# A change to a kernel

A Trainium2 kernel in Tile. Each change is traced through the code before it is run; then its result is given, and at the end why.

## The inputs

From the reference program:

~~~python
D_MODEL = 1024
BATCH = 1
SEQ = 256
DEPTH = 1
HEAD_DIM = 64
N_HEADS_FOX = 8
N_HEADS_DIL = 8
D_FOX = N_HEADS_FOX * HEAD_DIM
D_DIL = N_HEADS_DIL * HEAD_DIM
D_MIX = D_FOX + D_DIL
D_PROJ = 3 * D_FOX + 3 * D_DIL + N_HEADS_FOX
DIL_PATTERNS = ((128, 1), (512, 4), (2048, 16))
BLOCK = 128
ROPE_THETA = 10000.0
N_GROUPS = 4
EXPERTS_PER_GROUP = 8
N_EXPERTS = N_GROUPS * EXPERTS_PER_GROUP
TOP_K_INNER = 2
D_EXPERT = 512
EPS = 1e-6
NEG = -1e30
FORGET_BIAS_INIT = 3.0
DEPTH_2 = 2
GRID_W = 64
CTX_LEN = 256
N_DIFF_HEADS = 6
DIFF_HEAD_DIM = 64
DIFF_V_DIM = 2 * DIFF_HEAD_DIM
N_FOURIER_GROUPS = 4
FOURIER_GROUP_DIM = 64
ATTN_QK_W = N_DIFF_HEADS * 2 * DIFF_HEAD_DIM
ATTN_V_W = N_DIFF_HEADS * DIFF_V_DIM
FOURIER_W = N_FOURIER_GROUPS * FOURIER_GROUP_DIM
EVEN_IN_W = 2 * ATTN_QK_W + ATTN_V_W + FOURIER_W
EVEN_MIX_W = ATTN_V_W + FOURIER_W
CONV_K = 3
N_EXPERTS_2 = 16
EC_CAPACITY_FACTOR = 2
D_EXPERT_2 = 1024
ROPE_BASE = 10000.0
Q_BLOCK = 128
N_ODD = DEPTH_2 // 2
def setup_inputs(seed=0):
    out = dict(first_inputs(seed))
    for name, value in second_inputs(seed + 1).items():
        if name != "x":
            out[name + "_2"] = value
    return out
def setup_inputs(seed=0):
    import zlib
    import numpy as np
    out = dict(_drawn_inputs(seed))
    spreads = {}
    factors = {'q_norm_fox': 4.823,
     'k_norm_fox': 3.163,
     'q_norm_dil': 2.936,
     'k_norm_dil': 3.381,
     'out_norm_fox': 2.724,
     'out_norm_dil': 3.616,
     'b_router_group': 8.0,
     'b_router_expert': 4.656,
     'norm_mix_2': 5.848,
     'norm_ffn_2': 6.842,
     'attn_q_norm_2': 8.0,
     'attn_k_norm_2': 8.0,
     'lam_q1_2': 3.204,
     'lam_k1_2': 3.01,
     'lam_q2_2': 4.155,
     'lam_k2_2': 3.607,
     'attn_subln_2': 8.0}
    for name, (base, spread) in spreads.items():
        noise = np.random.default_rng([zlib.crc32(name.encode()), seed]).standard_normal(out[name].shape)
        drawn = base * np.exp(spread * noise) if base else spread * noise
        out[name] = __import__('jax').numpy.asarray(drawn.astype(out[name].dtype))
    for name, factor in factors.items():
        out[name] = (out[name] * factor).astype(out[name].dtype)
    return out
~~~

## The kernel

This version passes the check below. Parts that the changes do not touch are left out, as marked.

~~~python
import math
from contextlib import ExitStack
import numpy as np
import concourse.bass as bass
import concourse.tile as tile
from concourse import mybir
from concourse._compat import with_exitstack
F32 = mybir.dt.float32
I32 = mybir.dt.int32
F32R = mybir.dt.float32r
BF16 = mybir.dt.bfloat16
AF = mybir.ActivationFunctionType
# ... lines 13 to 18 left out
RING = 6
RING2 = 2
CTX = (13, 15, 17, 18, 21, 22, 25, 26)
class Pack:
    def __init__(self):
        self.at, self.parts, self.n = {}, [], 0
    def add(self, name, a):
        a = np.asarray(a).reshape(128, -1)
        self.at[name] = (self.n, self.n + a.shape[1])
        self.parts.append(a)
        self.n += a.shape[1]
# ... lines 30 to 109 left out
BIG = ["x", "w_in", "w_out", "w_gate", "w_up", "w_down", "ctx_2", "ada_w_2", "attn_w_in_2", "attn_w_out_2",
       "conv_w_in_2", "conv_w_out_2", "moe_w_gate_2", "moe_w_up_2", "moe_w_down_2"]
def flow(units):
    live = []
    for u in units:
        next(u, None)
        live = [g for g in live if not next(g, True)]
        live.append(u)
    while live:
        live = [g for g in live if not next(g, True)]
def chain(units):
    last = iter(())
    for product, finish in units:
        next(product, None)
        for _ in last:
            pass
        for _ in product:
# ... lines 127 to 129 left out
    for _ in last:
        pass
class Stream:
# ... lines 133 to 135 left out
    def add(self, key, *srcs):
        self.plan.append((key, srcs))
# ... lines 138 to 140 left out
    def pump(self, upto=None):
        while self.at < (upto or len(self.plan)):
# ... lines 143 to 152 left out
            for src in srcs:
                n = math.prod(src.shape[1:])
                v = t[:, a:a + n]
                if len(srcs) > 1 and src.shape[1] == 8:
                    v = t.rearrange("p (a b) -> p a b", a=8)[:, :, a // 8:(a + n) // 8]
                elif len(src.shape) == 4:
                    v = v.rearrange("p (a b c) -> p a b c", a=src.shape[1], b=src.shape[2])
                else:
                    v = v.rearrange("p (a b) -> p a b", a=src.shape[1])
# ... lines 162 to 164 left out
    def take(self, key, a=8):
        return self.tiles[key].rearrange("p (a b) -> p a b", a=a)
    def done(self, *keys):
# ... lines 168 to 171 left out
class Net:
    def __init__(self, ctx, tc, I, packs, out, dbg=None):
        self.packs = packs
        self.ctx, self.tc, self.nc, self.I, self.out = ctx, tc, tc.nc, I, out
# ... lines 176 to 207 left out
    def rstd(self, ms, shape, more=None):
        nc, sm = self.nc, self.sm
        r = sm.tile(shape, F32, tag="rs_r", name="rs_r")
# ... lines 211 to 214 left out
        nc.gpsimd.tensor_tensor(r, r, self.mhalf.to_broadcast(shape), op=ALU.pow)
        return r
    def norm_T(self, src, xh, dst, G, SH, ps, tag, bufs, chunks=(0, 1)):
# ... lines 218 to 250 left out
    def staged(self, src, wk):
        t = [wk.tile([128, 512], F32R, tag=f"w{n}", name=f"w{n}", bufs=3) for n in "hl"]
        v = t
        if len(src.shape) == 3:
            v = [x.rearrange("p (a b) -> p a b", a=src.shape[1]) for x in t]
# ... lines 256 to 261 left out
    def product(self, w, lhs, nk, outs, wk, every):
        for k in range(nk):
            p = self.staged(w(k), wk)
            self.three(outs, [lhs(k, c) for c in range(2)], [p, p], k == 0, k == nk - 1)
            if (k + 1) % every == 0 and k + 1 < nk:
                yield
# ... lines 268 to 311 left out
    def plan(self):
        I, add = self.I, self.st.add
        def ada(l, v):
            src = I["ada_w_2"][l].rearrange("(p k) f -> p k f", k=8)
            for hf in range(2):
                f0 = v * 1024 + hf * 512
                add(("ada", l, v, hf), src[:, :, f0:f0 + 512])
        def out(name, w):
            w = w.rearrange("(k p) d -> p k d", p=128)
            for i in range(2):
                add((name, i), w[:, 4 * i:4 * i + 4, :])
        win = I["w_in"][0].rearrange("(p k) f -> p k f", k=8)
        def in1(col):
            w = win[:, :, col:col + 512]
            add(("in1", col), *((w[:, 0:4], w[:, 4:8]) if col == 512 else (w,)))
        for col in (512, 0, 1024):
            in1(col)
        ada(0, 0)
        in1(2048)
        ada(0, 1)
        in1(1536)
        in1(2560)
        out("out1", I["w_out"][0])
        ada(0, 2)
        ada(0, 3)
        win2 = I["attn_w_in_2"][0].rearrange("(p k) f -> p k f", k=8)
        for e in range(32):
            add(("g", 0, e), I["w_gate"][0, e].rearrange("(p k) f -> p k f", k=8))
            add(("u", 0, e), I["w_up"][0, e].rearrange("(p k) f -> p k f", k=8))
            add(("d", 0, e), I["w_down"][0, e].rearrange("(n p c) d -> p n c d", n=2, c=2))
            i = CTX.index(e) // 2 - 1 if e in CTX and CTX.index(e) % 2 == 0 else -1
            if i >= 0:
                add(("ctx", i), win2[:, :, 768 + 512 * i:1280 + 512 * i])
        ada(0, 4)
# ... lines 346 to 354 stand in the diff
        win3 = I["conv_w_in_2"][0].rearrange("(p k) f -> p k f", k=8)
        for q in range(2):
            for n in (1, 2, 0):
                f0 = n * 1024 + q * 512
                add(("in3", n, q), win3[:, :, f0:f0 + 512])
            ada(1, 3 + q)
        out("out3", I["conv_w_out_2"][0])
        ada(1, 5)
        self.plan_moe2(1)
    def plan_moe2(self, l):
        I = self.I
        for e in range(16):
            for n, name in (("g", "moe_w_gate_2"), ("u", "moe_w_up_2")):
                w = I[name][l, e].rearrange("(p k) f -> p k f", k=8)
# ... lines 369 to 376 stand in the diff
        self.sm = ctx.enter_context(tc.tile_pool(name="sm", bufs=3))
        self.st = Stream(nc, ctx.enter_context(tc.tile_pool(name="ring", bufs=RING)), RING)
        self.plan()
        x = self.x = cp.tile([128, 2, 1024], F32, name="x")
        self.new_xh()
        kp = cp.tile([128, self.packs["p"].n], F32, name="kp")
        nc.sync.dma_start(x[:, 0], I["x"][0, 0:128])
        nc.sync.dma_start(kp[:, 0:136], I["k_p"][:, 0:136])
        nc.sync.dma_start(x[:, 1], I["x"][0, 128:256])
        P = self.P = self.packed("p", kp)
        self.kp = kp
        self.ident, self.tris, self.ones = P("ident"), P("tris"), P("ones")
        self.mod = {}
        self.cnt16 = cp.tile([128, 2, 128], BF16, name="cnt16")
        self.mhalf = cp.tile([128, 1], F32, name="mhalf")
        nc.gpsimd.memset(self.mhalf, -0.5)
        self.iota32 = cp.tile([128, 32], F32, name="iota32")
        nc.gpsimd.iota(self.iota32, pattern=[[1, 32]], base=-1000, channel_multiplier=0,
                       allow_small_or_imprecise_dtypes=True)
        self.iota4 = cp.tile([128, 4, 32], F32, name="iota4")
        nc.gpsimd.iota(self.iota4, pattern=[[0, 4], [1, 32]], base=-1000, channel_multiplier=0,
# ... lines 398 to 414 left out
    def ada(self, *a):
        for _ in self.ada_unit(*a):
            pass
    def ada_unit(self, l, v, wk, ps, tag, ptag, on_pe, bufs=2, wait=0, pbufs=2, row=None):
# ... lines 419 to 423 left out
        for hf in range(2):
            w = self.st.take(("ada", l, v, hf))
            r = row[:, hf * 512:hf * 512 + 512]
# ... lines 427 to 437 left out
            self.st.done(("ada", l, v, hf))
        for _ in range(1 + wait):
            yield
# ... lines 441 to 467 left out
    def gate_rows(self, l, v, g, ps, tag, bufs=2):
# ... lines 469 to 478 left out
    def add_gated(self, b, gate, c, hf):
        nc = self.nc
        xs = self.x[:, c, hf * 512:hf * 512 + 512]
        nc.vector.tensor_tensor(b, b, gate[:, hf * 512:hf * 512 + 512], op=ALU.mult)
        nc.vector.tensor_tensor(xs, b, xs, op=ALU.add)
    def mixer1(self):
        nc, tc, I = self.nc, self.tc, self.I
        with ExitStack() as cx:
# ... lines 487 to 492 left out
            st = self.st
            st.pump(1)
            nc.sync.dma_start(ka, I["k_a"])
            st.pump(2)
            nc.sync.dma_start(self.kp[:, 136:], I["k_p"][:, 136:])
            nc.sync.dma_start(kb, I["k_b"])
            st.pump()
# ... lines 500 to 510 left out
            self.norm_T(lambda c: self.x[:, c, :], lambda c: self.xh[:, c], tuple(hT), self.P("g_mix"), None, ps, "pj", 4)
# ... lines 512 to 536 left out
            def banks():
                return [ps.tile([128, 512], F32, tag="pj", name="pj_ps", bufs=4) for _ in range(2)]
            def product(col, b, every):
                w = st.take(("in1", col))
                yield from self.product(lambda k: w[:, k, :], self.columns(hT), 8, b, wk, every)
                st.done(("in1", col))
            def fox_post(col, b):
# ... lines 544 to 553 left out
                yield
                dst = fqT if q else fkT
                for c in range(2):
                    for hq in range(2):
                        t = ps.tile([128, 4, 128], F32, tag="tp", name="ext_ps")
# ... lines 559 to 565 left out
            def dil_post(col, b, wait=0):
# ... lines 567 to 571 left out
                for _ in range(1 + wait):
                    yield
                for c in range(2):
                    t = ps.tile([128, 4, 128], F32, tag="tp", name="dil_ps")
# ... lines 576 to 584 left out
            def value_post(col, b):
                for c in range(2):
                    self.evac((vf if col == 1024 else vd)[:, c, :], b[c])
                yield
            def unit(col, post, every, *a):
                b = banks()
                yield from product(col, b, every)
                yield from post(col, b, *a)
            def pair(col, post, every=8):
                b = banks()
                return product(col, b, every), post(col, b)
# ... lines 596 to 598 left out
            def head(h, wait=1):
                j, dil = h // 2, h >= 8
                qT, kT = (dqT[:, h - 8, :], dkT[:, j - 4, :]) if dil else (fqT[:, h, :], fkT[:, h, :])
                v, mask = (vd, lncnt) if dil else (vf, causal)
                v = v[:, :, h % 8 * 64:h % 8 * 64 + 64]
                sc = ps.tile([128, 512], F32, tag="pj", name="sc_ps", bufs=4)[:, 0:384]
                nc.tensor.matmul(sc[:, 0:256], qT[:, 128:256], kT, start=True, stop=True)
                nc.tensor.matmul(sc[:, 256:384], qT[:, 0:128], kT[:, 0:128], start=True, stop=True)
                s = wk.tile([128, 384], F32, tag="s", name="s", bufs=3)
                nm = sm.tile([128, 2], F32, tag="nm", name="nm")
                l = sm.tile([128, 2], F32, tag="l", name="l")
                for i, (a, b) in enumerate(((0, 256), (256, 384))):
                    nc.vector.tensor_tensor_reduce(out=s[:, a:b], in0=sc[:, a:b], in1=mask[:, a:b], scale=-1.0,
                                                   scalar=3e38, op0=ALU.add, op1=ALU.min, accum_out=nm[:, i:i + 1])
                    nc.scalar.activation(s[:, a:b], s[:, a:b], AF.Exp, bias=nm[:, i:i + 1], scale=-1.0,
                                         accum_out=l[:, i:i + 1])
                nc.vector.reciprocal(l, l)
                for i, (a, b) in enumerate(((0, 256), (256, 384))):
                    nc.vector.tensor_scalar(s[:, a:b], s[:, a:b], l[:, i:i + 1], None, op0=ALU.mult)
                for _ in range(wait):
                    yield
                t = ps.tile([128, 384], F32, tag="tp", name="pT_ps")
                for i, a in enumerate((256, 0, 128)):
                    nc.tensor.transpose(t[:, i * 128:i * 128 + 128], s[:, a:a + 128], self.ident)
                pT = wk.tile([128, 384], F32, tag="pT", name="pT", bufs=1)
                self.evac(pT, t)
                yield
                o = av[h % 2 * 64:h % 2 * 64 + 64, :]
                nc.tensor.matmul(o, v[:, 0, :], pT[:, 0:256], start=True, stop=False)
                nc.tensor.matmul(o[:, 128:256], v[:, 1, :], pT[:, 256:384], start=False, stop=True)
                if h % 2:
                    hi, lo = (t[:, j % 4, :] for t in oT[j // 4])
                    nc.scalar.activation(hi, av, AF.Copy, scale=gout[:, j:j + 1])
                    nc.vector.scalar_tensor_tensor(lo, av, gout[:, j:j + 1], hi.bitcast(F32), op0=ALU.mult,
                                                   op1=ALU.subtract)
# ... lines 634 to 639 stand in the diff
            def ada(v):
                return self.ada_unit(0, v, wk, ps, "pj", "tp", True, 4)
            rs = {}
            def out(g, hf, every):
                w = st.take(("out1", g), 4)
                b = banks()
                yield from self.product(lambda k: w[:, k, hf * 512:hf * 512 + 512], self.columns(oT[g]), 4, b, wk, every)
                if g not in rs:
                    ss = sm.tile([128, 2], F32, name="oss")
                    nc.vector.tensor_reduce(out=ss, in_=oss[:, :, g, :], axis=AX.X, op=ALU.add)
                    rs[g] = self.rstd(ss, [128, 2])
                for c in range(2):
                    xs = self.x[:, c, hf * 512:hf * 512 + 512]
                    nc.vector.scalar_tensor_tensor(xs, b[c], rs[g][:, c:c + 1], xs, op0=ALU.mult, op1=ALU.add)
                if hf:
                    st.done(("out1", g))
            none = lambda: iter(())
            chain([pair(512, fox_post), pair(0, fox_post, 4), pair(1024, value_post, 4)])
            self.conditions()
            rt = self.rope_tables(c1, wk, cos, sin, (K("gdq"), K("gdk")), 1, "rt")
            lam_init = 0.8 - 0.6 * math.exp(-0.3 * 0)
            a0 = self.packs["a"].at["lam_q1_2"][0]
            lp = wk.tile([128, 2, 64], F32, tag="s", name="lp", bufs=3)
            nc.gpsimd.tensor_tensor(lp.rearrange("p a d -> p (a d)"), ka[:, a0:a0 + 128], ka[:, a0 + 128:a0 + 256],
                                    op=ALU.mult)
            le = sm.tile([128, 2], F32, name="le")
            nc.vector.tensor_reduce(out=le, in_=lp, axis=AX.X, op=ALU.add)
            nc.scalar.activation(le, le, AF.Exp)
            self.nlam = self.cp.tile([128, 1], F32, name="nlam")
            nc.vector.tensor_tensor(self.nlam, le[:, 1:2], le[:, 0:1], op=ALU.subtract)
            nc.vector.tensor_scalar(self.nlam, self.nlam, -lam_init, None, op0=ALU.add)
            self.subln = self.cp.tile([128, 1], F32, name="subln")
            nc.vector.tensor_scalar(self.subln, self.P("subln"), 1.0 - lam_init, None, op0=ALU.mult)
            oT[0] = [c1.tile([128, 4, 256], F32R, tag="ext", name="oTf", bufs=2) for _ in range(2)]
            dkT = c1.tile([128, 4, 256], F32, tag="dk", name="dkT")
            flow([ada(0), unit(2048, dil_post, 2, 2), head(0), head(1), head(2), ada(1), head(3), head(4), head(5), head(6),
                  head(7)])
            dqT = c1.tile([128, 8, 256], F32, tag="fq", name="dqT")
            nc.gpsimd.memset(dqT, 0.0)
            o1 = c1.tile([128, 8, 256], F32R, tag="fk", name="oTd")
            oT[1] = [o1[:, 0:4], o1[:, 4:8]]
            chain([pair(1536, dil_post), pair(2560, value_post)])
            flow([head(8, 2), out(0, 0, 1), head(9, 2), head(10, 2), ada(2), head(11, 2), out(0, 1, 1), head(12, 2),
                  head(13, 2), head(14, 2), head(15, 2), out(1, 0, 1)])
            for _ in out(1, 1, 4):
                pass
            self.ada(0, 3, wk, ps, "pj", "tp", True, 4)
        self.dump("x1", self.x)
    def router(self, ps, hT, cols):
        nc = self.nc
        n = sum(w(0).shape[1] for w in cols)
        b = ps.tile([128, 2, n], F32, tag="a", name="rt_ps", bufs=3)
        for c in range(2):
            a = 0
            for w in cols:
                m = w(0).shape[1]
                for k in range(8):
                    nc.tensor.matmul(b[:, c, a:a + m], hT(k)[:, c * 128:c * 128 + 128], w(k),
                                     start=k == 0, stop=k == 7)
                a += m
        return b
    def half_T(self, wk):
        t = [wk.tile([128, 4, 256], F32, tag="xgT", name="hTh") for _ in range(2)]
        return lambda k: t[k // 4][:, k % 4, :]
    def experts(self, ne, F, posm, comb, G, SH, tiles, wk, ps, y, hook=None, gate=None):
        nc = self.nc
        Fh = F // 2
        nch = Fh // 128
        xgT = None
        for e in range(ne):
# ... lines 710 to 724 left out
            wg, wu, wd, done = tiles(e)
            sl = (e % 4) * 32
            gu = ps.tile([128, Fh], F32, tag="a", name="gu_ps", bufs=3)
            for k in range(8):
                for j in range(4):
                    w = (wu if j < 2 else wg)(k)
# ... lines 731 to 733 left out
            done("g")
            h = wk.tile([64, nch, 128], F32, tag="h", name="h")
            hs = wk.tile([64, Fh], F32, tag="hs", name="hs")
            nc.scalar.activation(hs, gu[64:128, :], AF.Silu)
            nc.vector.tensor_tensor(h, gu[0:64, :].rearrange("p (m c) -> p c m", c=nch),
                                    hs.rearrange("p (m c) -> p c m", c=nch), op=ALU.mult)
            wt = ps.tile([128, 512], F32, tag="t", name="t_ps", bufs=1)
            for c in range(2):
                wdup = wk.tile([128, 128], F32, tag="wdup", name="wdup", bufs=4)
                nc.vector.tensor_scalar(wdup, self.iota4.rearrange("p j s -> p (j s)"), posm[:, c, e:e + 1],
                                        comb[:, c, e:e + 1], op0=ALU.is_equal, op1=ALU.mult)
                nc.tensor.transpose(wt[:, c * 128:c * 128 + 128], wdup, self.ident)
            WT = wk.tile([128, 256], F32, tag="WT", name="WT")
            self.evac(WT, wt[:, 0:256])
            ht = ps.tile([128, 512], F32, tag="t", name="t_ps", bufs=1)
            for c in range(nch):
                nc.tensor.transpose(ht[:, c * 64:c * 64 + 64], h[:, c, :], self.ident[0:64, 0:64])
            hT = wk.tile([128, nch, 64], F32, tag="eh", name="eh")
            self.evac(hT.rearrange("p c s -> p (c s)"), ht[:, 0:nch * 64])
            q = 2 * nch // 4
            for hf in range(2):
                d = ps.tile([128, 512], F32, tag="a", name="d_ps", bufs=3)
                for i in range(q):
# ... lines 757 to 763 stand in the diff
                if gate is None:
                    self.evac(ysb, d)
                else:
                    nc.vector.tensor_tensor(ysb, d, gate[:, hf * 512:hf * 512 + 512], op=ALU.mult)
                for c in range(2):
                    nc.tensor.matmul(y[c][hf], WT[:, c * 128:c * 128 + 128], ysb, start=e == 0, stop=e == ne - 1)
            if hook:
                hook(e)
    def first_hot(self, z, mx, n, name):
        nc, sm = self.nc, self.sm
        v = sm.tile([128, 2, n], F32, tag=name + "v", name=name + "v", bufs=1)
        nc.vector.tensor_tensor(v, z, mx[:, :, None].to_broadcast([128, 2, n]), op=ALU.is_ge)
        nc.vector.tensor_tensor(v, v, self.rank[:, None, 0:n].to_broadcast([128, 2, n]), op=ALU.mult)
        mv = sm.tile([128, 2], F32, tag=name + "m", name=name + "m", bufs=1)
        nc.vector.tensor_reduce(out=mv, in_=v, axis=AX.X, op=ALU.max)
        oh = sm.tile([128, 2, n], F32, tag=name + "o", name=name + "o", bufs=1)
        nc.vector.tensor_tensor(oh, v, mv[:, :, None].to_broadcast([128, 2, n]), op=ALU.is_equal)
        return oh
    def prefix(self, ps, m, n):
        nc = self.nc
        b = ps.tile([128, 3, n], F32, tag="a", name="pre_ps", bufs=3)
        tris, ones = self.cnt16[:, 0], self.cnt16[:, 1]
        nc.tensor.matmul(b[:, 0, :], tris, m[:, 0, :], start=True, stop=True)
        nc.tensor.matmul(b[:, 1, :], ones, m[:, 0, :], start=True, stop=False)
        nc.tensor.matmul(b[:, 1, :], tris, m[:, 1, :], start=False, stop=True)
        nc.tensor.matmul(b[:, 2, :], ones, m[:, 0, :], start=True, stop=False)
# ... lines 790 to 797 stand in the diff
        nc, tc, I, sm = self.nc, self.tc, self.I, self.sm
        with ExitStack() as cx:
            wk = cx.enter_context(tc.tile_pool(name="m1_wk", bufs=2, reuse_waits="tile"))
            ps = cx.enter_context(tc.tile_pool(name="m1_ps", bufs=1, space=PSUM))
            hT = self.half_T(wk)
            self.norm_T(lambda c: self.x[:, c, :], lambda c: self.xh[:, c], hT, self.P("g_ffn"), None, ps, "a", 3)
            z = self.router(ps, hT, [self.wcols("wr1")])
            ze = sm.tile([128, 2, 32], F32, name="ze", bufs=1)
            zg = sm.tile([128, 2, 4], F32, name="zg", bufs=1)
            nc.vector.tensor_tensor(zg, z[:, :, 32:36], self.P("brg")[:, None, :].to_broadcast([128, 2, 4]), op=ALU.add)
            nc.vector.tensor_tensor(ze, z[:, :, 0:32], self.P("bre")[:, None, :].to_broadcast([128, 2, 32]), op=ALU.add)
            mg = sm.tile([128, 2], F32, name="mg")
            nc.vector.tensor_reduce(out=mg, in_=zg, axis=AX.X, op=ALU.max)
            ohg = self.first_hot(zg, mg, 4, "g")
            nc.vector.tensor_tensor(zg, zg, mg[:, :, None].to_broadcast([128, 2, 4]), op=ALU.subtract)
            nc.scalar.activation(zg, zg, AF.Exp)
            pg = sm.tile([128, 2], F32, name="pg")
            nc.vector.tensor_reduce(out=pg, in_=zg, axis=AX.X, op=ALU.add)
            nc.vector.tensor_scalar(ohg, ohg, -1.0, 1e30, op0=ALU.add, op1=ALU.mult)
            z4 = ze.rearrange("p c (g e) -> p c g e", g=4)
            nc.vector.tensor_tensor(z4, z4, ohg[:, :, :, None].to_broadcast([128, 2, 4, 8]), op=ALU.add)
# ... lines 819 to 830 left out
            g1 = sm.tile([128, 2], F32, name="g1")
            nc.vector.scalar_tensor_tensor(g1, m2, 1.0, pg, op0=ALU.add, op1=ALU.mult)
            nc.vector.reciprocal(g1, g1)
            nc.vector.tensor_tensor(m2, m2, g1, op=ALU.mult)
            comb = sm.tile([128, 2, 32], F32, name="comb", bufs=1)
            posm = sm.tile([128, 2, 32], F32, name="posm", bufs=1)
            nc.vector.scalar_tensor_tensor(posm, mask, -1000.0, pos[:, 0:2, :], op0=ALU.mult, op1=ALU.add)
            nc.vector.tensor_tensor(comb, oh1, g1[:, :, None].to_broadcast([128, 2, 32]), op=ALU.mult)
            nc.vector.tensor_tensor(oh2, oh2, m2[:, :, None].to_broadcast([128, 2, 32]), op=ALU.mult)
            nc.vector.tensor_tensor(comb, comb, oh2, op=ALU.add)
            self.dump("comb1", comb)
            self.over = sm.tile([128, 2, 32], F32, name="over", bufs=1)
            nc.vector.tensor_scalar(self.over, pos[:, 0:2, :], 31.5, None, op0=ALU.is_ge)
            nc.vector.tensor_tensor(self.over, self.over, comb, op=ALU.mult)
            most = sm.tile([128, 1], F32, name="most", bufs=1)
            nc.vector.tensor_reduce(out=most, in_=pos[:, 2, :], axis=AX.X, op=ALU.max)
            self.most = sm.tile([128, 1], I32, name="most_i", bufs=1)
            nc.vector.tensor_copy(self.most, most)
            y = [[ps.tile([128, 512], F32, name=f"y{c}{h}") for h in range(2)] for c in range(2)]
            def tiles(e):
                wg, wu = (self.st.take((n, 0, e)) for n in "gu")
# ... lines 852 to 858 stand in the diff
                    steps.pop(0)()
            self.experts(32, 512, posm, comb, self.P("g_ffn"), None, tiles, wk, ps, y, hook)
            self.add_out(y)
    def moe1_overflow(self):
        nc, tc, I, sm = self.nc, self.tc, self.I, self.sm
        n = nc.values_load(self.most[0:1, 0:1], min_val=0, max_val=256)
        with ExitStack() as cx:
            wk = cx.enter_context(tc.tile_pool(name="ov_wk", bufs=1, reuse_waits="tile"))
            ps = cx.enter_context(tc.tile_pool(name="ov_ps", bufs=1, space=PSUM))
            with tc.If(n > 32):
                hT = wk.tile([128, 8, 256], F32, name="ov_hT8")
                for k in range(8):
                    t = ps.tile([128, 2, 128], F32, name="ov_xT")
                    for c in range(2):
                        nc.tensor.transpose(t[:, c, :], self.xh[:, c, k, :], self.ident)
                    nc.vector.tensor_scalar(hT[:, k, :], t.rearrange("p c t -> p (c t)"), self.P("g_ffn")[:, k:k + 1], None,
                                            op0=ALU.mult)
                ctr = wk.tile([128, 1], F32, name="ctr")
                nc.vector.memset(ctr, -1000.0)
                with tc.For_i(0, 32, 1) as e:
                    ds = bass.ds(e, 1)
                    wd = wk.tile([128, 4, 1024], F32, name="ov_d")
                    nc.sync.dma_start(wd, I["w_down"][0, ds].rearrange("o (p k) f -> p (o k) f", k=4))
# ... lines 882 to 888 left out
                    for c in range(2):
# ... lines 890 to 897 left out
                        hs = wk.tile([128, 512], F32, name="ov_hs")
                        nc.scalar.activation(hs, g, AF.Silu)
                        h = wk.tile([128, 4, 128], F32, name="ov_h")
                        nc.vector.tensor_tensor(h, u.rearrange("p (m c) -> p c m", c=4),
                                                hs.rearrange("p (m c) -> p c m", c=4), op=ALU.mult)
# ... lines 903 to 907 left out
                        for hf in range(2):
                            d = ps.tile([128, 512], F32, name="ov_dp")
                            for k in range(4):
                                nc.tensor.matmul(d, eT[:, k, :], wd[:, k, hf * 512:hf * 512 + 512],
                                                 start=k == 0, stop=k == 3)
                            xs = self.x[:, c, hf * 512:hf * 512 + 512]
                            nc.vector.scalar_tensor_tensor(xs, d, w[:, c:c + 1], xs, op0=ALU.mult, op1=ALU.add)
        self.dump("x2", self.x)
    def context_steps(self, ce, wk, ps):
        nc, tc, I, sm = self.nc, self.tc, self.I, self.sm
# ... lines 918 to 932 left out
        def project(i, c):
            b = ps.tile([128, 512], F32, tag="a", name="cx_ps", bufs=3)
            w = self.st.take(("ctx", i))
            for k in range(8):
                nc.tensor.matmul(b, hcT[:, k, c * 128:c * 128 + 128], w[:, k, :], start=k == 0, stop=k == 7)
            if c:
                self.st.done(("ctx", i))
# ... lines 940 to 953 left out
    def mixer2(self):
        nc, tc, I, sm = self.nc, self.tc, self.I, self.sm
        with ExitStack() as cx:
# ... lines 957 to 959 left out
            st = self.st
# ... lines 961 to 964 left out
            self.ada(0, 4, wk, ps, "pj", "tp", True, 4)
# ... lines 966 to 970 left out
            self.norm_T(lambda c: self.x[:, c, :], lambda c: self.xh[:, c], tuple(hT), self.mod["G", 0, 1, 0],
                        self.mod["SH", 0, 0, 0], ps, "pj", 4)
            kT, v = self.kT2, self.v2
            def banks(n=2):
                return [ps.tile([128, 512], F32, tag="pj", name="pj2_ps", bufs=4) for _ in range(n)]
            def product(col, b):
                w = st.take(("in2", col))
                yield from self.product(lambda k: w[:, k, :], self.columns(hT), 8, b, wk, 8)
                st.done(("in2", col))
            def post(b, n, which, h0, also):
# ... lines 981 to 987 left out
                yield
                for c in range(2 if n else 0):
                    t = ps.tile([128, 4, 128], F32, tag="tp", name="qk_ps")
# ... lines 991 to 1005 left out
            def head(h, c, wait=1):
                l = sm.tile([128, 2], F32, tag="l2", name="l2")
                p = []
                for m in range(2):
                    s = ps.tile([128, 512], F32, tag="pj", name="sc2_ps", bufs=4)
                    nc.tensor.matmul(s, qT[:, 2 * h + m, c * 128:c * 128 + 128], kT[:, h, :], start=True, stop=True)
                    nm = sm.tile([128, 1], F32, tag="nm2", name="nm2")
                    nc.vector.tensor_reduce(out=nm, in_=s, axis=AX.X, op=ALU.max, negate=True)
                    pm = room[0][:, 2 * m + c, :]
                    nc.scalar.activation(pm, s, AF.Exp, bias=nm, accum_out=l[:, m:m + 1])
                    p.append(pm)
                nc.vector.reciprocal(l, l)
                nc.vector.tensor_tensor(l[:, 1:2], l[:, 1:2], nlam, op=ALU.mult)
                nc.scalar.activation(p[1], p[1], AF.Copy, scale=l[:, 1:2])
                nc.vector.scalar_tensor_tensor(p[0], p[0], l[:, 0:1], p[1], op0=ALU.mult, op1=ALU.add)
                for _ in range(wait):
                    yield
                t = ps.tile([128, 4, 128], F32, tag="tp", name="aT_ps")
                for i in range(4):
                    nc.tensor.transpose(t[:, i, :], p[0][:, i * 128:i * 128 + 128], self.ident)
                ta = room[1][:, c, :].rearrange("p (i q) -> p i q", i=4)
                self.evac(ta, t, True)
                yield
                o = ps.tile([128, 128], F32, tag="av", name="av2_ps")
                for i in range(4):
                    nc.tensor.matmul(o, ta[:, i, :], v[:, i, h * 128:h * 128 + 128], start=i == 0, stop=i == 3)
                sq = wk.tile([128, 128], F32, tag="sq2", name="sq2", bufs=1)
                nc.scalar.activation(sq, o, AF.Square, scale=128 ** -0.5, accum_out=oss[:, c, h:h + 1])
                r = self.rstd(oss[:, c, h:h + 1], [128, 1])
                a = wk.tile([128, 128], F32, tag="att", name="att")
                nc.vector.tensor_scalar(a, o, r, None, op0=ALU.mult)
                yield
                t = ps.tile([128, 128], F32, tag="tp", name="attT_ps")
                nc.tensor.transpose(t, a, self.ident)
                hi, lo = part(h, c)
                nc.scalar.activation(hi, t, AF.Copy, scale=subln)
                nc.vector.scalar_tensor_tensor(lo, t, subln, hi.bitcast(F32), op0=ALU.mult, op1=ALU.subtract)
            def fourier():
# ... lines 1044 to 1046 left out
                ft = [wk.tile([128, 2, 256], F32, tag="xn", name="ft", bufs=2) for _ in range(2)]
                for s in range(2):
                    b = ps.tile([128, 2, 2, 128], F32, tag="pj", name="ft_ps", bufs=4)
# ... lines 1050 to 1054 left out
                yield
                b = ps.tile([128, 2, 256], F32, tag="pj", name="fo_ps", bufs=4)
                for j in range(2):
                    nc.tensor.matmul(b[:, j, :], cd, ft[0][:, j, :], start=True, stop=False)
                    nc.tensor.matmul(b[:, j, :], sd, ft[1][:, j, :], start=False, stop=True)
                for c in range(2):
                    for j in range(2):
                        hi, lo = part(6 + j, c)
                        self.split(hi, lo, b[:, j, c * 128:c * 128 + 128])
            room, lows = [], {}
            high = self.cp.tile([128, 2, 8, 128], F32R, tag="xh", name="high")
            part = lambda k, c: (high[:, c, k, :], lows[k // 4][c][:, k % 4, :])
            def f_at(c):
                if not room:
                    room.extend(c1.tile([128, 4, 512], F32, tag=f"hT{n}", name=f"room{n}") for n in "hl")
                return room[1][:, 2, c * 256:c * 256 + 256]
            tabs = wk.tile([128, 1024], F32, tag="ada_row", name="tabs", bufs=1)[:, 0:512]
            nc.gpsimd.dma_start(tabs, I["k_c"])
            chain([pair(768, 8, 1, 0), pair(0, 8, 0, 0), pair(1280, 4, 1, 4, lambda c: v[:, c, 0:256]),
                   pair(1792, 0, 0, 0, lambda c: v[:, c, 256:768]), pair(512, 4, 0, 4, f_at)])
            for _ in fourier():
# ... lines 1076 to 1082 stand in the diff
                for _ in self.product(lambda k: w[(k + 6) % 8 // 4][:, (k + 6) % 4, hf * 512:hf * 512 + 512],
                                      lambda k, c: part((k + 6) % 8, c), 8, b, wk, 8):
                    pass
# ... lines 1086 to 1092 stand in the diff
        nc, tc, I, sm = self.nc, self.tc, self.I, self.sm
        with ExitStack() as cx:
            wk = cx.enter_context(tc.tile_pool(name="e_wk", bufs=2, reuse_waits="tile"))
            c1 = cx.enter_context(tc.tile_pool(name="e_c", bufs=1, reuse_waits="tile"))
            ps = cx.enter_context(tc.tile_pool(name="e_ps", bufs=2, space=PSUM))
            hT = [c1.tile([128, 8, 256], F32R, name=f"hT{n}") for n in "hl"]
            self.norm_T(lambda c: self.x[:, c, :], lambda c: self.xh[:, c], tuple(hT), self.mod["G", 1, 1, 0],
                        self.mod["SH", 1, 0, 0], ps, "pj", 5)
            row, gate = (self.xh[:, i].rearrange("p k m -> p (k m)") for i in range(2))
            st = self.st
            cw = self.P("conv_w", pattern="p (t j) -> p t j", t=3)
            zT = [c1.tile([128, 8, 256], F32R, name=f"zT{n}") for n in "hl"]
            self.gate_rows(1, 2, gate, ps, "tp")
            for q in range(2):
                w = {n: st.take(("in3", n, q)) for n in (1, 2, 0)}
                for jj in range(4):
                    j = 4 * q + jj
                    b = {}
                    for n in (1, 2, 0):
                        b[n] = ps.tile([128, 256], F32, tag="pj", name="cv_ps", bufs=5)
                        for kh in range(2):
# ... lines 1114 to 1128 left out
                st.done(*[("in3", n, q) for n in (1, 2, 0)])
                for _ in self.ada_unit(1, 3 + q, wk, ps, "pj", "tp", True, 5, 0, 2, row):
                    pass
            w = [st.take(("out3", i), 4) for i in range(2)]
            for hf in range(2):
                b = [ps.tile([128, 512], F32, tag="pj", name="o3_ps", bufs=5) for _ in range(2)]
                for _ in self.product(lambda k: w[k // 4][:, k % 4, hf * 512:hf * 512 + 512], self.columns(zT), 8, b, wk, 8):
                    pass
                for c in range(2):
                    self.add_gated(b[c], gate, c, hf)
            st.done(("out3", 0), ("out3", 1))
            for _ in self.ada_unit(1, 5, wk, ps, "pj", "tp", True, 5, 0, 2, row):
                pass
        self.dump("x5", self.x)
    def moe2(self, l):
        nc, tc, I, sm = self.nc, self.tc, self.I, self.sm
        with ExitStack() as cx:
# ... lines 1146 to 1178 left out
            tb = tau[:, None, :].to_broadcast([128, 2, 16])
            nc.vector.tensor_tensor(ge[:, :, 0:16], aff, tb, op=ALU.is_gt)
            nc.vector.tensor_tensor(ge[:, :, 16:32], aff, tb, op=ALU.is_equal)
            pre = self.prefix(ps, ge, 32)
            need = sm.tile([128, 16], F32, name="need", bufs=1)
            nc.vector.tensor_scalar(need, pre[:, 2, 0:16], -1.0, 32.0, op0=ALU.mult, op1=ALU.add)
            nb = need[:, None, :].to_broadcast([128, 2, 16])
            sel = sm.tile([128, 2, 16], F32, name="sel", bufs=1)
            nc.vector.tensor_tensor(sel, pre[:, 0:2, 16:32], nb, op=ALU.is_lt)
            nc.vector.tensor_tensor(sel, sel, ge[:, :, 16:32], op=ALU.mult)
            nc.vector.tensor_tensor(sel, sel, ge[:, :, 0:16], op=ALU.add)
            posm = sm.tile([128, 2, 16], F32, name="posm2", bufs=1)
            nc.vector.tensor_tensor(posm, pre[:, 0:2, 16:32], nb, op=ALU.min)
            nc.vector.tensor_tensor(posm, posm, pre[:, 0:2, 0:16], op=ALU.add)
            nc.vector.scalar_tensor_tensor(posm, sel, -1000.0, posm, op0=ALU.mult, op1=ALU.add)
            y = [[ps.tile([128, 512], F32, name=f"z{c}{h}") for h in range(2)] for c in range(2)]
            def tiles(e):
                def halves(name):
                    t = [self.st.take((name, 1 + l, e, i), 4) for i in range(2)]
                    return lambda k: t[k // 4][:, k % 4, :]
# ... lines 1199 to 1205 stand in the diff
        self.dump(f"x{4 + 2 * l}", self.x)
    def build(self):
        nc, tc = self.nc, self.tc
        self.setup()
        self.mixer1()
        with tc.tile_pool(name="ce", bufs=1, reuse_waits="tile") as ce:
            self.kT2 = ce.tile([128, 6, 512], F32, name="kT2")
            self.v2 = ce.tile([128, 4, 768], F32, name="v2")
            self.moe1(ce)
            self.moe1_overflow()
            self.mixer2()
        self.st.widen(self.ctx.enter_context(tc.tile_pool(name="ring2", bufs=RING2, reuse_waits="tile")), RING2)
        self.new_xh()
# ... lines 1219 to 1225 stand in the diff
        Net(ctx, tc, I, packs, out, dbg).build()
def arrays_of(inputs):
    packs = small_inputs(inputs)
    arrays = {n: np.ascontiguousarray(inputs[n]) for n in BIG}
    arrays.update({f"k_{key}": pack.array() for key, pack in packs.items()})
    return arrays, packs
def kernel(**inputs):
    import concourse.bacc as bacc
    from concourse.bass_utils import run_bass_kernel_spmd
    nc = bacc.Bacc("TRN2", target_bir_lowering=False, num_devices=1)
    arrays, packs = arrays_of(inputs)
    I = {n: nc.dram_tensor(f"in_{n}", a.shape, mybir.dt.from_np(a.dtype), kind="ExternalInput").ap()
         for n, a in arrays.items()}
    out = nc.dram_tensor("out", (1, 256, 1024), F32, kind="ExternalOutput").ap()
    with tile.TileContext(nc) as tc:
        kernel_body(tc, I, packs, out)
    r = run_bass_kernel_spmd(nc, [{f"in_{n}": a for n, a in arrays.items()}], core_ids=[0])
    return r.results[0]["out"]
~~~

## The check

Each version is built for the chip and then run in the instruction-level simulator with its race detector on. The run must end, and the outputs must be finite and agree with the reference within bounds. A version can fail by a data race, a semaphore race, a deadlock, NaN or inf, wrong values, a read of memory that it has not written, or a refusal by the build. The simulator fills memory that was never written with NaN and refuses most reads of bytes that still belong to an earlier tile. Tile gives a tile its slot at its first write; tiles of one tag take their slots in the order in which the code first writes them, while other ready work may be reordered; a deadlock over slots is found when the kernel is built. The race detector takes semaphore waits and drains, with what follows from them, as order. Queue order serves between TensorE's matmuls and transposes, except in the row-tile case below; on another engine it does not order a compute instruction's write after an earlier compute instruction's read, whatever the distance. It also counts as data races, when nothing orders them, two engines on one PSUM bank and 32-partition quadrant, reads included; two matmuls from different row tiles of one tiling mode into one bank and quadrant; and two Pool instructions in which different Q7 cores both read or both write the same 16 partitions, the cores being counted from each operand's start partition. A wait on an engine's compute instruction covers its earlier compute instructions. Most reads of SBUF or PSUM bytes last written under another tensor's name are refused, padding included.

## Change 1, to the kernel above

~~~diff
--- before.py
+++ after.py
@@ -346,9 +346,9 @@
         for c0 in (768, 0, 1280, 1792):
             add(("in2", c0), win2[:, :, c0:c0 + 512])
         add(("in2", 512), win2[:, :, 512:768], win2[:, :, 2304:2560])
-        out("out2", I["attn_w_out_2"][0])
         ada(0, 5)
         ada(1, 0)
+        out("out2", I["attn_w_out_2"][0])
         ada(1, 1)
         ada(1, 2)
         self.plan_moe2(0)
@@ -369,8 +369,10 @@
                 for i in range(2):
                     self.st.add((n, 1 + l, e, i), w[:, 4 * i:4 * i + 4, :])
             w = I["moe_w_down_2"][l, e].rearrange("(n p c) d -> n p c d", n=2, c=4)
+            if (l, e) == (1, 15):
+                w = I["moe_w_down_2"][l, e].rearrange("(n p c) (h d) -> h p n c d", n=2, c=4, h=2)
             for i in range(2):
-                self.st.add(("d", 1 + l, e, i), w[i])
+                self.st.add(("d", 1 + l, e, i), *((w[i][:, 0], w[i][:, 1]) if len(w[i].shape) == 4 else (w[i],)))
     def setup(self):
         nc, tc, I, ctx = self.nc, self.tc, self.I, self.ctx
         cp = self.cp = ctx.enter_context(tc.tile_pool(name="cp", bufs=1))
@@ -634,6 +636,7 @@
                     sq = wk.tile([128, 256], F32, tag="osq", name="osq", bufs=1)
                     nc.scalar.activation(sq, av, AF.Square, scale=512 ** -0.5)
                     yield
+                    yield
                     for c in range(2):
                         nc.tensor.matmul(oss[:, c, j // 4, j % 4:j % 4 + 1], sq[:, c * 128:c * 128 + 128],
                                          self.ones[:, 0:1], start=True, stop=True)
@@ -757,7 +760,7 @@
                     for j in range(4):
                         n, c = (j * q + i) // nch, (j * q + i) % nch
                         nc.tensor.matmul(d[32 * j:32 * j + 32, :], hT[:, c, n * 32:n * 32 + 32],
-                                         wd(n, c)[:, hf * 512:hf * 512 + 512], start=i == 0, stop=i == q - 1)
+                                         wd(n, c, hf), start=i == 0, stop=i == q - 1)
                 if hf:
                     done("d")
                 ysb = wk.tile([128, 512], F32, tag="ysb", name="ysb", bufs=3)
@@ -790,8 +793,8 @@
         nc.tensor.matmul(b[:, 2, :], ones, m[:, 1, :], start=False, stop=True)
         return b
     def add_out(self, y):
-        for c in range(2):
-            for h in range(2):
+        for h in range(2):
+            for c in range(2):
                 xs = self.x[:, c, h * 512:h * 512 + 512]
                 self.nc.vector.tensor_tensor(xs, y[c][h], xs, op=ALU.add)
     def moe1(self, ce):
@@ -852,7 +855,7 @@
                 wd = self.st.take(("d", 0, e), 4)
                 def done(n):
                     self.st.done(*((("g", 0, e), ("u", 0, e)) if n == "g" else (("d", 0, e),)))
-                return (lambda k: wg[:, k, :]), (lambda k: wu[:, k, :]), (lambda n, c: wd[:, 2 * n + c, :]), done
+                return (lambda k: wg[:, k, :]), (lambda k: wu[:, k, :]), (lambda n, c, hf: wd[:, 2 * n + c, hf * 512:hf * 512 + 512]), done
             steps = self.context_steps(ce, wk, ps)
             def hook(e):
                 if e in CTX:
@@ -1076,7 +1079,10 @@
                 lows[1] = [wk.tile([128, 4, 128], F32R, tag="ro", name="low1", bufs=2) for _ in range(2)]
             lows[0] = [wk.tile([128, 4, 128], F32R, tag="xn", name="low0", bufs=2) for _ in range(2)]
             gate = self.gate_rows(0, 2, room[1][:, 2:4, :].rearrange("p a b -> p (a b)"), ps, "tp")
-            flow([head(h, c) for h in range(6) for c in range(2)])
+            units = [head(h, c) for h in range(6) for c in range(2)]
+            for i, (l, v_) in ((4, (0, 5)), (9, (1, 0))):
+                units.insert(i, self.ada_unit(l, v_, wk, ps, "pj", "tp", True, 4))
+            flow(units)
             w = [st.take(("out2", i), 4) for i in range(2)]
             for hf in range(2):
                 b = banks()
@@ -1086,7 +1092,7 @@
                 for c in range(2):
                     self.add_gated(b[c], gate, c, hf)
             st.done(("out2", 0), ("out2", 1))
-            for l, v_ in ((0, 5), (1, 0), (1, 1), (1, 2)):
+            for l, v_ in ((1, 1), (1, 2)):
                 self.ada(l, v_, wk, ps, "pj", "tp", True, 4)
         self.dump("x3", self.x)
     def mixer3(self):
@@ -1199,7 +1205,10 @@
                 def done(n):
                     self.st.done(*[(m, 1 + l, e, i) for m in ("gu" if n == "g" else "d") for i in range(2)])
                 wd = [self.st.take(("d", 1 + l, e, i), 4) for i in range(2)]
-                return halves("g"), halves("u"), (lambda n, c: wd[n][:, c, :]), done
+                if (l, e) == (1, 15):
+                    wh = [self.st.take(("d", 1 + l, e, i), 8) for i in range(2)]
+                    return halves("g"), halves("u"), (lambda n, c, hf: wh[hf][:, 4 * n + c, :]), done
+                return halves("g"), halves("u"), (lambda n, c, hf: wd[n][:, c, hf * 512:hf * 512 + 512]), done
             gate = self.gate_rows(l, 5, wk.tile([128, 1024], F32, name="gate", bufs=1), ps, "a", 3)
             self.experts(16, 1024, posm, aff, G, SH, tiles, wk, ps, y, None, gate)
             self.add_out(y)
@@ -1219,7 +1228,9 @@
         self.moe2(0)
         self.mixer3()
         self.moe2(1)
-        nc.sync.dma_start(self.out[0].rearrange("(c p) d -> p c d", p=128), self.x)
+        for h in range(2):
+            hs = slice(512 * h, 512 * h + 512)
+            nc.sync.dma_start(self.out[0].rearrange("(c p) d -> p c d", p=128)[:, :, hs], self.x[:, :, hs])
 @with_exitstack
 def kernel_body(ctx, tc, I, packs, out, dbg=None):
     with tc.manual_schedule(engines={SP}):
~~~

### Trace

1. The hunks in the diff's order.
 - Plan: ring loads `out2` (two) move behind `ada(0,5)` and `ada(1,0)` (four).
 - `plan_moe2`: for (1,15) each down tile is loaded from two sources, split by output half.
 - mixer1 `head`: one more `yield` between the write of `sq` (tag `osq`, bufs=1) and the matmuls into PSUM tile `oss`.
 - `experts`: `wd(n, c, hf)` replaces a slice of `wd(n, c)`.
 - `add_out`: loop order becomes h outside, c inside, over PSUM `y` and `self.x`.
 - `moe1` `tiles`: the lambda takes `hf`.
 - mixer2: `ada_unit` for (0,5) and (1,0) enter the flow at positions 4 and 9, using tags `pj`, `tp`, `ada_row`; the later loop keeps only (1,1) and (1,2).
 - `moe2` `tiles`: expert 15 of layer 1 takes its down tiles as a=8.
 - Final store: two DMAs, one for each 512-column half.

2. Does the ring order match consumption? Mixer2 takes `in2` 768, 0, 1280, 1792, 512 in the chain, then ada(0,5), ada(1,0), then `st.take(("out2", i), 4)`, then (1,1), (1,2). The new plan has that order. Six tiles (four ada, two out2) fit `RING = 6`. The body of `done` is left out. The printed orders agree.

3. Are the split down tiles laid out as they are read? The rearranged `w` is [h, p, n, c, d] = [2, 128, 2, 4, 512]. `w[i][:, 0]` is [128, 4, 512], so n = 2048 per source and `src.shape[1] == 8` is false; the shape has three dims, giving `"p (a b) -> p a b"` with a=4. The second source should land at 2048 (the advance of `a` is in left-out lines). `take(..., 8)` gives [128, 8, 512], and `wh[hf][:, 4 * n + c, :]` is row 4n+c of column half hf, the bytes that `wd[n][:, c, hf*512...]` named before. In moe1 the slice only moves into the lambda. Each operand stays [128, 512].

4. Extra `yield`: could the next odd head's `sq` be written before this head's is read, with a single `osq` slot? `flow` starts unit T, then advances the live units in start order. In the first flow, wait=1: start t, S1 at t+1, S2 (`sq`) at t+2, empty at t+3, `oss` matmuls at t+4. h1 starts at 3: write 5, read 7. h3 at 6: write 8, read 10. h5 at 8: write 10, read 12. At pass 10, h3 stands before h5 in `live`, so the read is traced before the new write. h7 at 10: write 12, behind h5's read at 12. In the second flow, wait=2: S1 at t+2, S2 at t+3, matmuls at t+5. h9 at 2: 5 and 7. h11 at 5: 8 and 10. h13 at 8: 11 and 13. h15 at 10: 13 and 15, with h13 ahead in the list. The single slot is respected throughout.

5. Who else depends on when the `oss` matmuls are traced? `out(g, hf, every)` does: `nc.vector.tensor_reduce(out=ss, in_=oss[:, :, g, :], axis=AX.X, op=ALU.add)` under `if g not in rs`. For g=0 the only producers are heads 1, 3, 5, 7; the first flow drains them before the second begins. For g=1 the producers are heads 9, 11, 13, 15, with j = 4, 5, 6, 7, filling columns 0 to 3.

6. Run `out(1, 0, 1)` by hand. Second flow positions: h8=0, out(0,0)=1, h9=2, h10=3, ada=4, h11=5, out(0,1)=6, h12=7, h13=8, h14=9, h15=10, out(1,0)=11. `product` with nk=4, every=1 yields only when `k + 1 < nk`. Pass 11: k=0, yield. Pass 12: k=1, yield. Pass 13: k=2, yield. Pass 14: k=3, no yield, so `product` ends and the same `next` proceeds to `tensor_reduce` over `oss[:, :, 1, :]`.
 - h15: pass 10 scores, yield. Pass 11 second wait yield. Pass 12 transposes, yield. Pass 13 the `av` matmuls, hi/lo, `sq`, first yield. Pass 14 resumes straight into the added `yield`. Pass 15 matmuls into `oss[:, c, 1, 3:4]`.
 - Before the change h15 issued those matmuls on pass 14, and h15 precedes out(1,0) in `live`, so the write came just before the read. Now the read is traced on pass 14 and the write on pass 15.

7. Can anything restore the order? Tile derives dependencies from the accesses in traced order; a write traced after the read becomes a write-after-read, so the reduce cannot wait for h15. The dependency runs the wrong way. No other printed line writes `oss[:, :, 1, 3]`: the matmuls are at `[:, c, j // 4, j % 4]`, and only j=7 reaches it. The allocation of `oss` is in left-out lines, so a clearing write there cannot be excluded; the printed producers use `start=True, stop=True`, which needs none. Another head's first matmul does not supply data: by the Trainium skill's PSUM page, `first_mm` clears has-written bits over the bank and quadrants, never the data. So the reduce reads two fp32 columns on all 128 partitions that nothing printed has written.

8. The consequence: `ss` feeds `rs[1]`, kept for `out(1, 1, 4)` also, and `self.x` is updated with it. Were the column cleared, group 1's norm would lack two of its eight heads and values would be wrong; uncleared, the read is of unwritten PSUM. The operand k=3 itself is ready: h15 writes `oT[1]` on pass 13, before pass 14.

9. Remaining places. The mixer2 insertions: `tabs` shares `ada_row` with bufs=1, but `fourier()` is run to its end before the flow, and printed heads read no `tabs`. Layer 0's gate row 2 is read by `gate_rows` before the insertions. The transposes' `tp` tag and the four `pj` banks rotate as in mixer1's flow, which mixes ada units with heads. The body of `ada_unit` is partly left out. `add_out` touches four disjoint (c, h) blocks, so its order is free. The final DMAs cover disjoint halves of `self.x`, each after both of its adds by Tile's tracked dependency; together they cover all 1024 columns.

10. Weighing: one certain fault, on every schedule, is the reduce of `oss[:, :, 1, :]` one pass ahead of head 15's write. The forecast is a read of never-written PSUM, caught there; if the simulator let it through, the NaN fill would reach `x`, and a hidden clear would turn it into wrong values.

Verdict before the run: it reads memory that it has not written, or goes out of bounds (chance of passing: 4 in 100).

### Result

The version read memory that it had not written, or went out of bounds.

~~~text
RuntimeError: Attempt to read data for psum tensor av_ps_245 (id: 7) accessed memory that's partially uninitialized
~~~

## Trying a fix

Step 6 found it: `out(1, 0, 1)` reduces `oss[:, :, 1, :]` on pass 14, before head 15 writes its column on pass 15. The message names `av_ps_245`, likely the PSUM tensor holding `oss`. One idle flow position supplies the missing pass and keeps the added `yield`.

~~~diff
--- before.py
+++ after.py
@@ -684,5 +684,5 @@
             chain([pair(1536, dil_post), pair(2560, value_post)])
             flow([head(8, 2), out(0, 0, 1), head(9, 2), head(10, 2), ada(2), head(11, 2), out(0, 1, 1), head(12, 2),
-                  head(13, 2), head(14, 2), head(15, 2), out(1, 0, 1)])
+                  head(13, 2), head(14, 2), head(15, 2), none(), out(1, 0, 1)])
             for _ in out(1, 1, 4):
                 pass
~~~

With `none()` at position 11, `out(1, 0, 1)` starts on pass 12 and reaches its reduce on pass 15. Head 15 writes column 3 on that pass too and stands earlier in `live`, so the write is traced first. No tile or PSUM bank is added. What remains open is a second fault that this early stop hid, in the mixer2 insertions, whose `ada_unit` body is partly left out, or in the split down tiles; the printed lines speak against both. Chance of passing: 84 in 100.

The patched version passed the check.

The pass bears out the recount of the passes; the patched version was not run on a chip. The patch cures the fault: `none()` keeps the added `yield` and puts head 15's matmuls before the reduce. All four of `out(1, 0, 1)`'s products are traced one pass later with it. Waiting inside `out`, between `product` and the reduce, would move only the reduce and what follows it in `out`, not the products. That `oss` lies in the named tensor is inferred, since its declaration is left out: the patch moves only `out(1, 0, 1)`, whose printed PSUM reads are its `pj_ps` banks and `oss`.

## Why change 1 failed

Tile takes its dependencies from the traced order, which the passes of `flow` fix here, so a read traced before its write does not wait for it. Before the change both fell on one pass, and the earlier place of `head(15, 2)` in `live` put the write first.

A chip would be harmed: the reduce takes whatever PSUM held, and `rs[1]` scales both column halves added to `self.x` (not run).

The trace in hindsight. The forecast was right, and by the real cause. Step 6 decided it, and step 7 closed the escape through dependencies; both hold. Step 7's open doubt, a clearing write in left-out lines, is settled if `oss` lies in the named tensor: the message's "partially uninitialized" then speaks against one. Step 1's "PSUM tile `oss`" rested on a left-out declaration; the message likely places it inside a larger tile. Steps 2, 3 and 9 relied partly on the unseen bodies of `done`, `pump` and `ada_unit`; the patched version keeps those hunks, so the check accepts them together, though none was tested alone.

To carry over. When a `yield` is added to one generator in a round-robin such as `flow`, recount the passes of its later writes and reads against every other unit that touches the same bytes, above all the last producer against the last consumer.
